# A change to a kernel

A Trainium2 kernel in Tile. Each change is traced through the code before it is run; then its result is given, and at the end why.

## The inputs

From the reference program:

~~~python
D_MODEL = 1024
BATCH = 1
SEQ = 512
DEPTH = 2
N_MIXERS = 2
HEAD_SIZE = 64
N_HEADS = D_MODEL // HEAD_SIZE
DECAY_LORA = max(32, int(round(D_MODEL ** 0.5 * 1.8 / 32)) * 32)
AAA_LORA = max(32, int(round(D_MODEL ** 0.5 * 1.8 / 32)) * 32)
GATE_LORA = max(32, int(round(D_MODEL ** 0.8 * 0.6 / 32)) * 32)
D_FF = int(round(8 * D_MODEL / 3 / 256)) * 256
CONV_WIDTH = 31
N_RWKV = (DEPTH + 1) // 2
N_CONV = DEPTH // 2
RMS_EPS = 1e-6
LN_EPS = 1e-5
GN_EPS = 64e-5
L2_EPS = 1e-12
kernel_name = 'hybrid_rwkv7_conformer_macaron'
_first_inputs = setup_inputs
_narrow_inputs = setup_inputs
~~~

The reference program's inputs, by name, type and shape:

~~~text
x: float32 [1, 512, 1024]
norm_gains: float32 [2, 3, 1024]
ffn_w_gate: float32 [2, 2, 1024, 2816]
ffn_w_up: float32 [2, 2, 1024, 2816]
ffn_w_down: float32 [2, 2, 2816, 1024]
rwkv_mu: float32 [1, 6, 1024]
rwkv_w_rkv: float32 [1, 3, 1024, 1024]
rwkv_w0: float32 [1, 1024]
rwkv_w1: float32 [1, 1024, 64]
rwkv_w2: float32 [1, 64, 1024]
rwkv_a0: float32 [1, 1024]
rwkv_a1: float32 [1, 1024, 64]
rwkv_a2: float32 [1, 64, 1024]
rwkv_g1: float32 [1, 1024, 160]
rwkv_g2: float32 [1, 160, 1024]
rwkv_k_k: float32 [1, 1024]
rwkv_k_a: float32 [1, 1024]
rwkv_r_k: float32 [1, 16, 64]
rwkv_ln_gain: float32 [1, 1024]
rwkv_ln_bias: float32 [1, 1024]
rwkv_w_out: float32 [1, 1024, 1024]
conv_w_in: float32 [1, 1024, 2048]
conv_b_in: float32 [1, 2048]
conv_dw: float32 [1, 31, 1024]
conv_dw_b: float32 [1, 1024]
conv_ln_gain: float32 [1, 1024]
conv_ln_bias: float32 [1, 1024]
conv_w_out: float32 [1, 1024, 1024]
conv_b_out: float32 [1, 1024]
final_norm: float32 [1024]
~~~

## The kernel

This version passes the check below. Parts that the changes do not touch are left out, as marked.

~~~python
import heapq
import math
from contextlib import ExitStack
import numpy as np
import concourse.bass as bass
import concourse.bacc as bacc
import concourse.tile as tile
from concourse import mybir
from concourse.bass_utils import run_bass_kernel_spmd
F32 = mybir.dt.float32
F32R = mybir.dt.float32r
I32 = mybir.dt.int32
AF = mybir.ActivationFunctionType
ALU = mybir.AluOpType
P = 128
T = 512
D = 1024
NB = D // P
F = 2816
FB = F // P
GRP = 11
WT = 8
CH = 64
NC = T // CH
TB = T // P
H = T // 2
HB = TB // 2
GL = 80
CW = 31
RMS_EPS = 1e-6
LN_EPS = 1e-5
GN_EPS = 64e-5
L2_EPS = 1e-12
DEC = math.exp(-0.5)
SLOT = 520
NSLOT = 76
WB = 2
YW = 6
LOOK = 60
AHEAD = 3
VECS = ["g0", "g1", "g2", "g3", "g4", "g5", "fin",
        "mu0", "mu1", "mu2", "mu3", "mu4", "mu5",
        "w0", "a0", "kk", "ka", "rk", "lng", "lnb",
        "cba", "cbg", "dwb", "clg", "clb", "cbo"]
VIX = {n: i for i, n in enumerate(VECS)}
LEVELS = [16, 32]
TAPS = [(22, 9)] * 4 + [(12, 7)] * 4
HJ = 11
DEFER = 600
DKIND = ("v", "w")
WG = [(0, 8)]
ORDER = """K(0,1,2,3)+X("lora")+X("mr")+W2(0,1)+R(0,1)+A(0)+W2(2,3)+R(2,3)+A(1)
+K(4,5)+W2(4,5)+R(4,5)+K(6,7)+W2(6,7)+R(6,7)+X("g1")+X("mv")+V(0,1)
+B(0)+V(2,3)+A(2)+B(1)+V(4,5)+A(3)+B(2)+V(6,7)+A(4)+B(3)+A(5)+W(0,(0,8))+X("prep",1,0)
+B(4)+F(2)+A(6)+B(5)+F(2)+A(7)+B(6)+F(2)+B(7)""".replace("\n", "")
def cols(h):
    return slice(0, T) if h == 2 else slice(h * H, h * H + H)
def program():
    def gu(f, js, h=2):
        return [("gu", f, j, h) for j in js]
    def dn(f, js, last, h=2):
        return [("dn", f, tuple(js), m, h, last) for m in range(NB)]
    def ffn(f, j0=0):
        g = GRP if j0 < GRP else FB
        out = gu(f, range(j0, g)) + dn(f, range(g), g == FB)
        if g < FB:
            out += gu(f, range(g, FB)) + dn(f, range(g, FB), True)
        return out
    fill = gu(1, range(HJ), 0)
    K = lambda *ps: [("k", p) for p in ps]
    R = lambda *ps: [("r", p) for p in ps]
    V = lambda *ps: [("v", p) for p in ps]
    W2 = lambda *ps: [("w2", p) for p in ps]
    A = lambda u: [("a", u)]
    B = lambda u: [("b", u)]
    W = lambda h, g: [("w", h, m, g) for m in range(NB)]
    F = lambda n: [fill.pop(0) for _ in range(min(n, len(fill)))]
    out = [("prep", 0, 2)] + ffn(0) + [("rwkv",)]
    out += eval(ORDER, {}, dict(K=K, R=R, V=V, W2=W2, A=A, B=B, W=W, F=F, X=lambda *s: [s]))
    out += fill
    out += [("w", 1, m, g) for g in WG for m in range(NB)] + [("prep", 1, 2)] + gu(1, range(HJ), 1) + ffn(1, HJ)
    out += [("prep", 2, 2)] + ffn(2)
    out += [("conv",), ("prep", 3, 2)] + ffn(3)
    return out
PROG = program()
def constants():
    i = np.arange(CH)
    s, t = i[:, None], i[None, :]
    two = lambda m: np.concatenate([m, m], 0).astype(np.float32)
    parts = {}
    parts["ones"] = np.ones((P, P), np.float32)
    parts["ident"] = np.eye(P, dtype=np.float32)
    parts["bones"] = np.kron(np.eye(2), np.ones((CH, CH))).astype(np.float32)
    for h in range(2):
        e = np.zeros((2, 1))
        e[h] = 1
        parts[f"id{h}"] = np.kron(e, np.eye(CH))
        parts[f"cen{h}"] = np.kron(e, np.eye(CH) - 1.0 / CH)
    strict, incl = (t > s), (t >= s)
    parts["gm"] = two(np.concatenate([strict, incl], 1))
    parts["id16"] = np.broadcast_to(np.eye(16).reshape(1, 256), (P, 256)).astype(np.float32)
    for b in LEVELS:
        parts[f"m{b}"] = two((s // (2 * b) == t // (2 * b)) & (s // b > t // b))
    parts["reset"] = np.broadcast_to((np.arange(T) % CH != 0), (P, T)).astype(np.float32)
    parts["sel"] = np.kron(np.eye(2), np.ones((CH, 1))).astype(np.float32)
    offs, o = {}, 0
    for k, v in parts.items():
        offs[k] = (o, o + v.shape[1])
        o += v.shape[1]
    return offs, np.concatenate(list(parts.values()), 1).astype(np.float32)
COFF, CARR = constants()
class Op:
    __slots__ = ("i", "engs", "meth", "args", "kw", "touch", "cost", "need", "succ", "ready",
                 "end", "eng", "aset", "rows", "bulk", "key")
SIGSET = {"Sigmoid": 1, "Tanh": 2, "Exp": 3, "Silu": 4}
class Sched:
    LAT = 0.2
    WINDOW = 1500
    TICK = 10.24 / 3
    WARM = 3072
    SMALL = 350
    MARG = 1.25
    def __init__(self, tc):
        self.tc = tc
        self.nc = tc.nc
        self.ops = []
        self.extra = []
        self.defer = 0
        self.hist = {}
        self.cap = {}
        self.tiles = {}
        self.vector = _Rec(self, "vector")
        self.scalar = _Rec(self, "scalar")
        self.gpsimd = _Rec(self, "gpsimd")
        self.tensor = _Rec(self, "tensor")
        self.sync = _Rec(self, "sync")
        self.both = _Rec(self, "vector", "gpsimd")
        self.copier = _Rec(self, "scalar", "vector")
    def tile(self, pool, shape, dtype, name, tag, bufs):
        t = pool.tile(shape, dtype, name=name, tag=tag, bufs=bufs)
        self.cap[tag] = bufs
        self.tiles[t.tensor.name] = tag
        return t
    @staticmethod
    def box(ap):
        dims = [tuple(d) for d in ap.ap]
        off = ap.offset
        name = ap.tensor.name
        if ap.space == bass.MemoryType.DRAM:
            return name, 0, 1, off, off + sum((n - 1) * s for s, n in dims) + 1
        ps, pn = dims[0]
        p0 = off // ps if ps else 0
        f0 = off - p0 * ps
        if ap.space == bass.MemoryType.PSUM:
            return name, p0, p0 + pn, 0, T
        return name, p0, p0 + pn, f0, f0 + sum((n - 1) * s for s, n in dims[1:]) + 1
    def after(self, eng, ap, n=1):
        self.extra.append([eng, ap, n])
    def add(self, engs, meth, args, kw):
        op = Op()
        op.i = len(self.ops)
        op.engs, op.meth, op.args, op.kw = engs, meth, args, kw
        op.need, op.succ, op.ready, op.end, op.eng = 0, [], 0.0, None, None
        op.aset, op.rows, op.bulk = None, 0.0, False
        op.key = (op.i + (self.defer if engs[0] == "tensor" else 0), op.i)
        aps = [a for a in args if isinstance(a, bass.AP)]
        aps += [a for a in kw.values() if isinstance(a, bass.AP)]
        n = 1
        for s, c in tuple(aps[0].ap)[1:]:
            n *= c
        if engs[0] == "tensor":
            op.bulk = args[1].dtype == F32R
            op.rows = n * (1 if op.bulk or meth == "transpose" else 2) * args[1].ap[0][1] / P
        op.cost = {e: self.price(e, meth, args, kw, aps, n) for e in engs}
        if meth == "activation":
# ... lines 176 to 178 left out
        for k, ap in enumerate(aps):
# ... lines 180 to 185 left out
            for e in h:
                o, w, a0, a1, b0, b1 = e
                if a0 < p1 and p0 < a1 and b0 < f1 and f0 < b1:
                    if (w or wr) and o is not op:
                        deps.add(o.i)
                    if wr and p0 <= a0 and a1 <= p1 and f0 <= b0 and b1 <= f1:
                        continue
                keep.append(e)
            keep.append((op, wr, p0, p1, f0, f1))
            self.hist[name] = keep
        for x in self.extra:
            if x[0] != engs[0]:
                continue
            x[2] -= 1
            name, p0, p1, f0, f1 = self.box(x[1])
            for o, w, a0, a1, b0, b1 in self.hist[name]:
                if w and a0 < p1 and p0 < a1 and b0 < f1 and f0 < b1 and o is not op:
                    deps.add(o.i)
        self.extra = [x for x in self.extra if x[2]]
        for d in deps:
            self.ops[d].succ.append(op)
        op.need = len(deps)
        self.ops.append(op)
    @staticmethod
    def lag(a, b):
        if b == "tensor":
            return 0.0 if a == "tensor" else 0.26
        if a == "tensor":
            return 0.2
        return 0.1 if a == b == "gpsimd" else 0.14
    def price(self, e, meth, args, kw, aps, n):
        if meth == "dma_start":
            op_n = n * aps[0].ap[0][1] * 4
            return op_n / 320e3 if e == "sync" else (4.4 if aps[0].space == bass.MemoryType.DRAM else 2.9 if op_n < 1e5 else 4.2)
        if e == "tensor":
            lhs = args[1]
            k, m = lhs.ap[0][1], lhs.ap[1][1]
            if lhs.dtype == F32R:
                return max(0.107, n * 0.4219e-3)
            if meth == "transpose":
                return 0.109
            full = max(0.2, n * 1.676e-3)
            return full if m > 64 else max(0.08, n * 0.95e-3)
        psum = any(a.space == bass.MemoryType.PSUM for a in aps)
        if e == "vector":
            if meth == "tensor_scalar" and not psum:
                return 0.115 + n * 0.9e-3 if n >= CH else 0.08
            fast = meth == "tensor_copy" and not psum
            ptr = sum(1 for a in aps[1:] if a.ap[0][1] >= CH and a.ap[1][1] == 1 and len(a.ap) == 2)
            return (66 + n * (0.5 if fast else 1.0)) / 960 + (0.06 if ptr and n >= CH else 0)
        if e == "scalar":
            ptr = sum(1 for a in aps[2:])
# ... lines 238 to 242 left out
        if meth == "tensor_scalar":
            return 0.14 + n * 5.2e-3
        return 0.11 + n * (2.23e-3 if len([a for a in aps if a.ap[1:]]) > 2 else 1.1e-3)
    def order(self):
        ops = self.ops
        users = {}
        for op in ops:
            for t in op.touch:
                users.setdefault(t, []).append(op.i)
        left = {t: len(u) for t, u in users.items()}
        ev = {}
        for t, u in users.items():
            ev.setdefault(self.tiles[t], []).append((u[0], 1, t))
            ev[self.tiles[t]].append((u[-1], -1, t))
        for l in ev.values():
            l.sort(key=lambda v: (v[0], -v[1]))
        evpos = {g: 0 for g in ev}
        live, free_at = {g: 0 for g in ev}, {g: [0.0] * self.cap[g] for g in ev}
        state = {t: 0 for t in users}
        win, act, warm = 0, 0.0, False
        clock = {"vector": 0.0, "scalar": 0.0, "gpsimd": 0.0, "tensor": 0.0, "sync": 0.0}
        dma = [0.0]
        aset = [None]
        ready = {e: [] for e in clock}
        ready["bulk"] = []
        done = [False] * len(ops)
        front = 0
        for op in ops:
            if op.need == 0:
                for e in op.engs:
                    heapq.heappush(ready[e], op.key)
        out = []
        def fits(op):
            new = {}
            for t in op.touch:
                if state[t] == 0:
                    new.setdefault(self.tiles[t], []).append(t)
            when = 0.0
            for g, ts in new.items():
                k = live[g] + len(ts)
                if k > self.cap[g]:
                    return None
                when = max(when, sorted(free_at[g])[len(ts) - 1])
                if op.i == front:
                    continue
                cnt = k
                l = ev[g]
                j = evpos[g]
                while j < len(l) and (l[j][0] < front and state[l[j][2]] == 2):
                    j += 1
                evpos[g] = j
                skip = set(ts)
                while j < len(l) and l[j][0] < op.i:
                    i, d, t = l[j]
                    j += 1
                    if t in skip:
                        continue
                    if d > 0:
                        if state[t] == 0:
                            cnt += 1
                            if cnt > self.cap[g]:
                                return None
                    elif state[t] != 2:
                        cnt -= 1
            return when
        total = len(ops)
        while len(out) < total:
            best = None
            for e, h in ready.items():
                if e == "bulk":
                    continue
                tmp, cand, n = [], None, 0
                while h and n < LOOK:
                    k = heapq.heappop(h)
                    i = k[1]
                    if done[i]:
                        continue
                    tmp.append(k)
                    n += 1
                    op = ops[i]
                    if i > front + self.WINDOW:
                        continue
                    if len(op.engs) > 1:
                        o = [x for x in op.engs if x != e][0]
                        if max(clock[o], op.ready) + op.cost[o] < max(clock[e], op.ready) + op.cost[e]:
                            continue
                    w = fits(op)
                    if w is None:
                        continue
                    st = max(clock[e], op.ready, w)
                    if cand is None or st < cand[0] - 1e-9:
                        cand = (st, i)
                    if st <= clock[e] + 1e-9:
                        break
                for k in tmp:
                    heapq.heappush(h, k)
                if cand and (best is None or cand < best[:2]):
                    best = (cand[0], cand[1], e)
            if best is None:
                f = ops[front]
                raise RuntimeError(f"cannot place {f.meth} {f.touch} {live} {f.need} {[t for t in state if state[t] == 1]}")
            st, i, e = best
            op = ops[i]
            if e == "tensor" and not op.bulk and st <= clock[e] + 0.3:
                rest = (win + 1) * self.TICK - st
                low = 0 < rest and act + self.SMALL * rest < self.WARM * self.MARG
                h = ready["bulk"]
                while low and h:
                    kj = heapq.heappop(h)
                    j = kj[1]
                    if done[j]:
                        continue
                    o = ops[j]
                    w = fits(o)
                    if w is not None and max(o.ready, w) <= st + 0.05:
                        st = max(clock[e], o.ready, w)
                        i, op = j, o
                    else:
                        heapq.heappush(h, kj)
                    break
            c = op.cost[e]
            if e == "tensor":
                while st >= (win + 1) * self.TICK:
                    warm, act, win = act >= self.WARM, 0.0, win + 1
                c *= 1 if warm else 2
                rest = (win + 1) * self.TICK - st
                f = min(1.0, rest / c)
                act += f * op.rows
                if f < 1:
                    warm, act, win = act >= self.WARM, (1 - f) * op.rows, win + 1
            if op.meth == "dma_start":
                clock[e] = st + (0.06 if e == "sync" else 0.09)
                if e == "sync":
                    dma[0] = max(dma[0], st) + c
                    op.end = dma[0] + 2.3
                else:
                    op.end = st + c
            else:
                if op.aset and op.aset != aset[0]:
                    if not (op.aset == 2 and aset[0]):
                        c += 1.3
                        aset[0] = op.aset
                op.end = st + c
                clock[e] = op.end
            op.eng = e
            done[i] = True
            out.append(op)
            while front < total and done[front]:
                front += 1
            for t in op.touch:
                g = self.tiles[t]
                if state[t] == 0:
                    state[t] = 1
                    live[g] += 1
                    free_at[g].remove(min(free_at[g]))
                left[t] -= 1
                if left[t] == 0:
                    state[t] = 2
                    live[g] -= 1
                    free_at[g].append(op.end + self.LAT)
            for s in op.succ:
                s.need -= 1
                s.ready = max(s.ready, op.end + self.lag(e, s.engs[0]))
                if s.need == 0:
                    for x in s.engs:
                        heapq.heappush(ready[x], s.key)
                    if s.bulk:
                        heapq.heappush(ready["bulk"], s.key)
        self.span = max(clock.values())
        return out
    def emit(self):
        for op in self.order():
            m = op.meth
            eng = getattr(self.nc, op.eng)
            if m == "copy":
                m = "copy" if op.eng == "scalar" else "tensor_copy"
            self.tc.keep_in_program_order(getattr(eng, m)(*op.args, **op.kw))
class _Rec:
    def __init__(self, s, *engs):
        self.s, self.engs = s, engs
    def __getattr__(self, meth):
        return lambda *a, **k: self.s.add(self.engs, meth, a, k)
class Net:
    def __init__(self, ctx, tc, xT, wst, cvec, cst, dwv, outT):
        self.tc = tc
        self.s = Sched(tc)
        self.nc = nc = self.s
        self.wst = wst
        self.outT = outT
        self.dwv = dwv
        ep = ctx.enter_context
        self.cp = ep(tc.tile_pool(name="cp", bufs=1))
        self.wp = ep(tc.tile_pool(name="wp", bufs=WB))
        self.sp = ep(tc.tile_pool(name="sp", bufs=NSLOT))
        self.ms = ep(tc.tile_pool(name="ms", bufs=2))
        self.ps = ep(tc.tile_pool(name="ps", bufs=6, space=bass.MemoryType.PSUM))
        self.dp = ep(tc.tile_pool(name="dp", bufs=1, space=bass.MemoryType.DRAM))
        self.vec = self.cp.tile([P, len(VECS), NB], F32, name="vec")
        nc.sync.dma_start(self.vec, cvec)
        self.x = []
        for b in range(NB):
            t = self.slot(f"x{b}")
            nc.sync.dma_start(t, xT[:, b])
            self.x.append(t)
        self.cst = self.cp.tile([P, cst.shape[1]], F32, name="cst")
        nc.sync.dma_start(self.cst, cst)
        self.wtiles = {}
        self.wnext = 0
        self.wpos = 0
        self.leng = nc.vector
        self.cnt = 0
        self.sq, self.rs, self.fs = {}, {}, {}
    def c(self, name):
        a, b = COFF[name]
        return self.cst[:, a:b]
    def slot(self, name, dt=F32, n=T):
        t = self.s.tile(self.sp, [P, SLOT], dt, name, "s", NSLOT)
        return t[:, :n]
    def v(self, name, b):
        return self.vec[:, VIX[name], b:b + 1]
    def psum(self, name):
        return self.s.tile(self.ps, [P, T], F32, name, "b", 6)
    def wfetch(self):
        i = self.wnext
        nc = self.nc
        self.wnext += 1
        raw = self.s.tile(self.wp, [P, WT, P], F32, f"wr{i}", "wr", 3)
        nc.sync.dma_start(raw, self.wst[i])
        h = self.s.tile(self.wp, [P, WT, P], F32R, f"wh{i}", "wh", WB)
        l = self.s.tile(self.wp, [P, WT, P], F32R, f"wl{i}", "wl", WB)
        nc.scalar.copy(h, raw)
        self.leng.tensor_tensor(l, raw, h.bitcast(F32), ALU.subtract)
        self.wtiles[i] = (h, l)
    def wblk(self):
        i, j = divmod(self.wpos, WT)
        self.wpos += 1
        while self.wnext <= i + 1 and self.wnext < self.wst.shape[0]:
            self.wfetch()
        h, l = self.wtiles[i]
        return h[:, j, :], l[:, j, :]
    def mmw(self, ps, wh, wl, xh, xl, start, stop):
        mm = self.nc.tensor.matmul
        mm(ps, wh, xh, start=start, stop=False)
        mm(ps, wh, xl, start=False, stop=False)
        mm(ps, wl, xh, start=False, stop=stop)
    def mm3(self, ps, xh, xl, start, stop):
        wh, wl = self.wblk()
        self.mmw(ps, wh, wl, xh, xl, start, stop)
    def proj(self, ps, acts):
        n = len(acts)
        for kb in range(n):
            self.mm3(ps, *acts[kb], kb == 0, kb == n - 1)
    def split(self, src, name, eng=None, out=None):
        nc = self.nc
        h, l = out or (self.slot(name + "h", F32R), self.slot(name + "l", F32R))
        nc.scalar.copy(h, src)
        (eng or nc.vector).tensor_tensor(l, src, h.bitcast(F32), ALU.subtract)
        return h, l
    def pair(self, out, lhs, rhs, start, stop):
        for h in range(2):
            sl = slice(CH * h, CH * h + CH)
            self.nc.tensor.matmul(out[sl], lhs[sl], rhs[sl], start=start, stop=stop)
    def turn(self, out, src):
        for t in range(TB):
            sl = slice(t * P, t * P + P)
            self.nc.tensor.transpose(out[:, sl], src[:, sl], self.c("ident"))
    def scratch(self, name):
        t = self.dp.tile([P, 2400], F32, name=name)
        view = lambda off, ap: bass.AP(tensor=t.tensor, offset=off, ap=ap)
        cs = CH * T + CH
        whole = [view(i * 4 * cs, [[T, P], [cs, n], [1, CH]]) for i, n in ((0, NC), (0, 4), (1, 4))]
        return whole + [view(h * CH * T, [[16 * T + 16, 32], [T, 16], [1, 16]]) for h in range(2)]
    def rsqrt(self, y, v, n):
        nc = self.nc
        self.cnt += 1
        y0 = self.s.tile(self.ms, [P, 64], I32, f"rq{self.cnt}", "rq", 2)[:, :n]
        a = self.s.tile(self.ms, [P, 64], F32, f"ra{self.cnt}", "ra", 2)[:, :n]
        nc.vector.tensor_scalar(y0, v.bitcast(I32), -0.5, 1597463007.0, ALU.mult, ALU.add)
        src = y0.bitcast(F32)
        for _ in range(3):
            nc.vector.tensor_tensor(a, src, src, ALU.mult)
            nc.vector.scalar_tensor_tensor(a, a, -0.5, v, ALU.mult, ALU.mult)
            nc.vector.scalar_tensor_tensor(y, a, 1.5, src, ALU.add, ALU.mult)
            src = y
    def prep_block(self, b, gname, nm, h, l, cs):
        nc = self.nc
        nc.scalar.mul(h, self.x[b][:, cs], self.v(gname, b))
        nc.vector.scalar_tensor_tensor(l, self.x[b][:, cs], self.v(gname, b), h.bitcast(F32),
                                       ALU.mult, ALU.subtract)
        return h, l
    def prep_full(self, gname, nm):
        return [self.prep_block(b, gname, nm, self.slot(f"{nm}h{b}", F32R),
                                self.slot(f"{nm}l{b}", F32R), cols(2)) for b in range(NB)]
    def prep_half(self, gname, nm, h):
        out = []
        for b in range(NB):
            if b % 2 == 0:
                th, tl = (self.slot(f"{nm}{x}{h}_{b}", F32R) for x in "hl")
            c = cols(b % 2)
            out.append(self.prep_block(b, gname, nm, th[:, c], tl[:, c], cols(h)))
        return out
    def sq_block(self, b, nm, h=2):
        nc = self.nc
        c = cols(h)
        if b == 0:
            if nm not in self.sq:
                self.sq[nm] = self.slot(f"{nm}sq")
            nc.scalar.activation(self.sq[nm][:, c], self.x[b][:, c], AF.Square)
        else:
            s = self.slot(f"{nm}sq{b}_{h}")[:, c]
            nc.scalar.activation(s, self.x[b][:, c], AF.Square)
            nc.gpsimd.tensor_tensor(self.sq[nm][:, c], self.sq[nm][:, c], s, ALU.add)
    def rstd(self, nm, h=2):
        nc = self.nc
        ts = range(*cols(h).indices(T))[::P]
        n = len(ts)
        if nm not in self.rs:
            self.rs[nm] = self.slot(nm + "rs")
        ps = self.psum(f"{nm}st{h}")
        for i, t in enumerate(ts):
            nc.tensor.matmul(ps[:, i:i + 1], self.sq[nm][:, t:t + P],
                             self.c("ones")[:, 0:1], start=True, stop=True)
        m = self.s.tile(self.ms, [P, TB], F32, f"{nm}ms{h}", "rm", 2)[:, :n]
        y = self.s.tile(self.ms, [P, TB], F32, f"{nm}ry{h}", "ry", 2)[:, :n]
# ... lines 567 to 569 left out
    def bcast(self, m, y, nm, r):
        nc = self.nc
        n = m.shape[1]
        self.rsqrt(y, m, n)
        bc = self.psum(nm + "bc")
        for t in range(n):
            nc.tensor.matmul(bc[:, t * P:(t + 1) * P], y[:, t:t + 1].broadcast_to([P, P]),
                             self.c("ident"), start=True, stop=True)
        nc.scalar.copy(r, bc[:, :n * P])
    def state(self, f):
        return self.fs.setdefault(f, {"acts": {}, "rs": set(), "hid": {}})
    def step_prep(self, f, h):
        g, nm = f"g{(0, 2, 3, 5)[f]}", f"f{f}_{h}"
        self.state(f)["acts"][h] = self.prep_full(g, nm) if h == 2 else self.prep_half(g, nm, h)
    def step_gu(self, f, j, h):
        nc = self.nc
        st = self.state(f)
        cs = cols(h)
        n = cs.stop - cs.start
        acts = st["acts"][h] if h in st["acts"] else [(a[:, cs], b[:, cs]) for a, b in st["acts"][2]]
        pg = self.psum(f"f{f}g{j}_{h}")[:, :n]
        self.proj(pg, acts)
        for i in ({0, 1} if h == 2 else {h}) - st["rs"]:
            whole = h == 2 and not st["rs"]
            self.rstd(f"n{f}", 2 if whole else i)
            st["rs"] |= {0, 1} if whole else {i}
            if whole:
                break
        rs = self.rs[f"n{f}"][:, cs]
        pu = self.psum(f"f{f}u{j}_{h}")[:, :n]
# ... lines 600 to 605 left out
        nc.vector.tensor_tensor(g, pu, s, ALU.mult)
        if j not in st["hid"]:
            st["hid"][j] = [self.slot(f"f{f}h{j}{x}", F32R) for x in "hl"]
        self.split(g, None, out=[t[:, cs] for t in st["hid"][j]])
    def step_dn(self, f, js, m, h, last):
        nc = self.nc
        cs = cols(h)
        hid = self.state(f)["hid"]
        pd = self.psum(f"f{f}d{m}_{js[0]}_{h}")[:, :cs.stop - cs.start]
        self.proj(pd, [[t[:, cs] for t in hid[j]] for j in js])
        x = self.x[m][:, cs]
        nc.vector.scalar_tensor_tensor(x, pd, 0.5, x, ALU.mult, ALU.add)
        if last:
            self.sq_block(m, ("nr", "n2", "nc", "nf")[f], h)
    def step_rwkv(self):
        nc = self.nc
        vec, gp, act = nc.vector, nc.gpsimd, nc.scalar
        rs = self.rstd("nr")
        self.xspill = xspill = self.dp.tile([P, NB, T], F32, name="xspill")
        xn = []
        for b in range(NB):
# ... lines 627 to 629 left out
            nc.sync.dma_start(xspill[:, b], self.x[b])
            xn.append(t)
        self.xn = xn
        self.om = om = self.cp.tile([P, 6, NB], F32, name="om")
        i0 = VIX["mu0"]
        gp.tensor_scalar(om, self.vec[:, i0:i0 + 6, :], -1.0, 1.0, ALU.mult, ALU.add)
        self.hv = hv = self.cp.tile([P, 3, NB], F32, name="hv")
        gp.tensor_scalar(hv[:, 0], self.vec[:, VIX["a0"]], 0.5, None, ALU.mult)
        gp.tensor_scalar(hv[:, 1], self.vec[:, VIX["ka"]], 0.5, None, ALU.mult)
        gp.tensor_scalar(hv[:, 2], self.vec[:, VIX["ka"]], -0.5, 1.0, ALU.mult, ALU.add)
        self.dl = [self.scratch(f"dl{i}") for i in range(2)]
# ... lines 641 to 645 left out
        self.ku, self.ru, self.vu, self.su = {}, {}, {}, {}
        self.yo, self.gate, self.back = {}, {}, False
        self.carry = self.slot("carry")
        self.units = {u: self.unit(u) for u in range(NB)}
        self.mk = self.mix(2)
        self.rn = {}
    def mix(self, i):
        nc = self.nc
        out = []
        for b in range(NB):
            t = self.slot(f"mt{i}_{b}")
            nc.scalar.mul(t, self.xn[b][:, 1:], self.om[:, i, b:b + 1])
            nc.vector.scalar_tensor_tensor(t, self.xn[b][:, :T], self.v(f"mu{i}", b), t,
                                           ALU.mult, ALU.add)
            out.append(self.split(t, f"mx{i}_{b}", nc.gpsimd if b % 2 else nc.vector))
        return out
    def unpack(self, d, nm, p, ps, op):
        for h in range(2):
            u = NB // 2 * h + p // 2
            if u not in d:
                d[u] = self.slot(f"{nm}{u}")
            op(d[u][:, cols(p % 2)], ps[:, cols(h)])
    def step_k(self, p):
# ... lines 669 to 671 left out
        ps = self.psum(f"k{p}")
        self.proj(ps, self.mk)
        self.unpack(self.ku, "ku", p, ps, nc.scalar.copy)
        sq = self.slot(f"ksq{p}")
        nc.scalar.activation(sq, ps, AF.Square, scale=self.v("kk", p))
        for t in range(TB):
            o = p % 2 * 2 * TB + t * 2
            nc.tensor.matmul(self.kps[:, o:o + 2], sq[:, t * P:(t + 1) * P],
                             self.c("sel"), start=True, stop=True)
        if p % 2:
            kn = self.s.tile(self.ms, [P, 4 * TB], F32, f"kn{p}", "kn", 2)
            self.rn[p // 2] = self.s.tile(self.ms, [P, 4 * TB], F32, f"rn{p}", "rn", NB // 2)
            nc.vector.tensor_scalar(kn, self.kps[:, :4 * TB], L2_EPS * L2_EPS, None, ALU.max)
            self.rsqrt(self.rn[p // 2], kn, 4 * TB)
    def step_lora(self):
        act = self.nc.scalar
        mw = self.mix(1)
        ma = self.mix(4)
# ... lines 690 to 694 left out
        lt = self.slot("lt")
        act.activation(lt[:CH], pw[:CH], AF.Tanh)
        act.copy(lt[CH:], pa[CH:])
        self.lth, self.ltl = self.split(lt, "lt")
    def step_w2(self, p):
        ps = self.psum(f"w2_{p}")
        wh, wl = self.wblk()
        self.mmw(ps, wh[:CH], wl[:CH], self.lth[:CH], self.ltl[:CH], True, True)
        self.unpack(self.su, "su", p, ps, lambda o, i: self.nc.scalar.activation(
            o, i, AF.Sigmoid, bias=self.v("w0", p)))
    def step_g1(self):
        nc = self.nc
        mg = self.mix(5)
        self.gh = []
        for i in range(2):
            ps = self.psum(f"g1_{i}")
            self.proj(ps, mg)
            t = self.slot(f"gl{i}")
            nc.scalar.activation(t, ps, AF.Sigmoid)
            self.gh.append(self.split(t, f"gl{i}", nc.gpsimd))
    def step_mr(self):
        self.mr = self.mix(0)
    def step_mv(self):
        self.mv = self.mix(3)
    def step_r(self, p):
        ps = self.psum(f"r{p}")
        self.proj(ps, self.mr)
        self.unpack(self.ru, "ru", p, ps, self.nc.scalar.copy)
    def step_v(self, p):
        ps = self.psum(f"v{p}")
        self.proj(ps, self.mv)
        self.unpack(self.vu, "vu", p, ps, self.nc.scalar.copy)
    def step_a(self, u):
        next(self.units[u])
    def step_b(self, u):
        next(self.units[u])
    def step_w(self, h, m, g):
        nc = self.nc
        u0 = NB // 2 * h
        if not self.back:
            self.back = True
            for b in range(NB):
                self.x[b] = self.slot(f"xr{b}")
                self.s.after("sync", self.yo[max(0, g[1] // 2 - 2)][1])
                nc.sync.dma_start(self.x[b], self.xspill[:, b])
        ps = self.psum(f"wo{h}_{m}_{g[0]}")[:, :H]
        self.s.after("tensor", self.yo[u0 + max(0, g[1] // 2 - 2)][1])
        self.proj(ps, [[t[:, cols(p % 2)] for t in self.yo[u0 + p // 2]] for p in range(*g)])
        x = self.x[m][:, cols(h)]
# ... lines 744 to 746 left out
    def unit(self, p):
# ... lines 748 to 752 left out
        nc = self.nc
        vec, gp, act = nc.vector, nc.gpsimd, nc.scalar
        S = lambda n: self.slot(f"{n}_{p}")
        c3 = lambda t: t.rearrange("p (c t) -> p c t", c=NC)
        bc = lambda m, n=NC: m.unsqueeze(1).broadcast_to([P, n, m.shape[1]])
        pa = self.psum(f"a2_{p}")
        if p >= AHEAD:
            self.s.after("tensor", self.gate[p - AHEAD])
        th = S("th")
        for i, pr in enumerate(prs):
            wh, wl = self.wblk()
            self.mmw(pa[:, cols(i)], wh[CH:], wl[CH:], lth[CH:, hc], ltl[CH:, hc], True, True)
        for i, pr in enumerate(prs):
            act.activation(th[:, cols(i)], pa[:, cols(i)], AF.Tanh, bias=hv[:, 0, pr:pr + 1], scale=0.5)
        cs = S("cs")
        self.s.after("vector", th)
# ... lines 769 to 771 left out
        gp.memset(pt[:, :, 0:1], 1.0)
        act.activation(pt[:, :, 1:], c3(cs), AF.Exp, scale=-DEC)
        ni = S("ni")
        act.activation(ni, cs, AF.Exp, scale=DEC)
        pn = self.psum(f"kn{p}")
        rb = S("rb")
        act.copy(rb.rearrange("p (i x t) -> p i x t", i=2, t=CH),
                 rn.rearrange("p (i x) -> p i x", i=2)[:, :, 2 * HB * hf:2 * HB * hf + 2 * HB]
                 .unsqueeze(3).broadcast_to([P, 2, 2 * HB, CH]))
        self.turn(pn, rb)
        kk = S("kk")
# ... lines 783 to 795 left out
        KA = lambda h, c: ka[h][c // 4][:, c % 4].rearrange("p a t -> p (a t)")
        pc = self.s.tile(self.ms, [P, NC], F32, f"pc{p}", "pc", 3)
# ... lines 798 to 824 left out
        for i in range(2):
            gp.tensor_tensor(bkh[i].rearrange("p (c x) -> p c x", x=P), bkc[i],
                             pc[:, 4 * i:4 * i + 4].unsqueeze(2).broadcast_to([P, NC // 2, P]), ALU.mult)
        gb = []
        mm = nc.tensor.matmul
        for lhs, tag, rows in ((ob, "b", own), (ok, "k", oth)):
            for i in range(2):
                ps = self.psum(f"G{tag}{p}_{i}")
                for ci in range(NC // 2):
                    c = i * (NC // 2) + ci
                    for h in range(2):
                        mm(ps[rows[h], ci * P:ci * P + P], bkc[i][own[h], ci, lhs[h]],
                           KA(h, c)[own[h]], start=True, stop=True)
                x3 = lambda t: t.rearrange("p (c x) -> p c x", x=P)
                if tag == "b":
                    g = S(f"Gb{i}")
                    vec.tensor_tensor(x3(g), x3(ps), bc(self.c("gm"), NC // 2), ALU.mult)
                    gb.append(g.rearrange("p (c k t) -> p c k t", k=2, t=CH))
                else:
                    for h in range(2):
# ... lines 845 to 847 left out
        G = lambda l, c, kind: l[c // 4][:, c % 4, kind, :]
# ... lines 849 to 853 left out
        for i in range(2):
            act.dma_start(dl[1 + i], gb[i][:, :, 0, :])
        for h in range(2):
            act.dma_start(lb[32 * h:32 * h + 32], dl[3 + h])
        self.s.after("gpsimd", gb[1])
        gp.tensor_copy(tb.rearrange("p a b -> p (a b)"), self.c("id16")[:P // 2])
        for i in range(15):
            n, m = 15 - i, i + 1
            o = tm[:, :n * m].rearrange("p (t c) -> p t c", c=m)
            vec.tensor_tensor(o, lb[:, i, i + 1:].unsqueeze(2).broadcast_to([P // 2, n, m]),
                              tb[:, i, :m].unsqueeze(1).broadcast_to([P // 2, n, m]), ALU.mult)
            vec.tensor_tensor(tb[:, i + 1:, :m], tb[:, i + 1:, :m], o, ALU.add)
        for h in range(2):
            act.dma_start(dt_[3 + h], tb[32 * h:32 * h + 32])
        t16 = S("t16")
        act.dma_start(c3(t16), dt_[0])
        tt, ti, xs = S("tt"), S("ti"), S("xs")
        vec.transpose(tt, t16)
        src = t16
        for b in LEVELS:
            ps = self.psum(f"X{p}_{b}")
            for c in range(NC):
                sl = slice(c * CH, c * CH + CH)
                self.pair(ps[:, sl], G(gb, c, 0), src[:, sl], True, True)
            vec.tensor_tensor(c3(xs), c3(ps), bc(self.c(f"m{b}")), ALU.mult)
            ps = self.psum(f"D{p}_{b}")
            for c in range(NC):
                sl = slice(c * CH, c * CH + CH)
                if b < 32:
                    self.pair(ps[:, sl], tt[:, sl], xs[:, sl], True, True)
                else:
                    self.pair(ps[:, sl], xs[:, sl], tt[:, sl], True, True)
            if b < 32:
                vec.tensor_tensor(ti, ps, src, ALU.add)
# ... lines 888 to 894 left out
        for i in range(2):
            ps = self.psum(f"tk{i}{p}")
            self.turn(ps, bkh[i])
            d = S(f"bk{i}")
            act.copy(d, ps)
            bk.append(d.rearrange("p (c h j) -> p c h j", h=2, j=CH))
        ps = self.psum(f"tv{p}")
        for c in range(NC):
            sl = slice(c * CH, c * CH + CH)
            for h in range(2):
                mm(ps[oth[h], sl], v[:, sl], self.c(f"cen{h}"), start=True, stop=True)
        MV, UV = [S(f"mv{h}") for h in range(2)], [S(f"uv{h}") for h in range(2)]
        for h in range(2):
            act.copy(UV[h][oth[h]], ps[oth[h]])
            act.copy(MV[h][oth[h]], ps[oth[h]])
            for i, pr in enumerate(prs):
                o = MV[h][own[h], i * H:i * H + CH]
# ... lines 912 to 916 left out
        ps = self.psum(f"bo{p}")
        nc.tensor.matmul(ps, self.c("bones"), k2, start=True, stop=True)
        vec.tensor_tensor(v, ps, v, ALU.mult)
        self.gate[p] = d
        for ci in range(NC):
# ... lines 922 to 926 left out
            pz = self.s.tile(self.ps, [P, T], F32, f"z{p}_{c}", "z", 2)
            z = self.s.tile(self.ms, [P, CH], F32, f"z{p}_{c}", "zs", 4)
            for h in range(2):
                mm(pz[own[h], 0:CH], KA(h, c)[:, :CH], MV[h][:, sl], start=True, stop=True)
            vec.tensor_copy(z, pz[:, 0:CH])
            self.pair(pz[:, CH:2 * CH], tt[:, sl], z, True, True)
            for h, e in ((0, nc.vector), (1, nc.scalar)):
                o = own[h]
                (e.tensor_copy if h == 0 else e.copy)(UV[h][o, sl], pz[o, CH:2 * CH])
            if last and hf:
                continue
            for h in range(2):
                mm(pz[own[h], 2 * CH:3 * CH], bk[c // 4][:, c % 4, h], UV[h][:, sl], start=True, stop=True)
            for h in range(2):
                o = own[h]
# ... lines 942 to 944 left out
        py = self.psum(f"y{p}")
        self.s.after("tensor", UV[1][own[1], YW * CH:YW * CH + CH], 2)
        for c in range(NC):
            sl = slice(c * CH, c * CH + CH)
            for h in range(2):
                mm(py[own[h], sl], MV[h][:, sl], KA(h, c)[:, CH:], start=True, stop=False)
            for h in range(2):
                o = own[h]
                mm(py[o, sl], UV[h][o, sl], G(gb, c, 1)[o], start=False, stop=True)
        y, sq = S("y"), S("ysq")
        act.copy(y, py)
        act.activation(sq, y, AF.Square)
        ps = self.psum(f"gs{p}")
        for t in range(TB):
            nc.tensor.matmul(ps[:, 2 * t:2 * t + 2], sq[:, t * P:(t + 1) * P], self.c("sel"),
                             start=True, stop=True)
        m = self.s.tile(self.ms, [P, 8], F32, f"gm{p}", "gm", 2)
        ry = self.s.tile(self.ms, [P, 8], F32, f"gr{p}", "gr", 2)
        vec.tensor_scalar(m, ps[:, :8], 1.0 / CH, GN_EPS, ALU.mult, ALU.add)
        self.rsqrt(ry, m, 8)
        ps = self.psum(f"gb{p}")
        rb = S("gr")
        act.copy(rb.rearrange("p (x t) -> p x t", t=CH), ry.unsqueeze(2).broadcast_to([P, 2 * TB, CH]))
        self.turn(ps, rb)
        vec.tensor_tensor(y, ps, y, ALU.mult)
# ... lines 970 to 972 left out
        pg = self.psum(f"g2_{p}")
        self.s.after("tensor", m)
        for j, pr in enumerate(prs):
            c = cols(j)
# ... lines 977 to 985 left out
    def step_conv(self):
        nc = self.nc
        vec, gp, act = nc.vector, nc.gpsimd, nc.scalar
        dw = self.cp.tile([P, NB, CW], F32, name="dw")
        nc.sync.dma_start(dw, self.dwv)
        acts = self.prep_full("g4", "cv")
        rs = None
        hp = []
        ident = self.c("ident")
        accs = []
        for b in range(NB):
            pa = self.psum(f"ca{b}")
            self.proj(pa, acts)
            if rs is None:
                rs = self.rstd("nc")
            pg = self.psum(f"cg{b}")
# ... lines 1002 to 1004 left out
            vec.tensor_tensor(tg, pg, rs, ALU.mult)
            act.activation(tg, tg, AF.Sigmoid, bias=self.v("cbg", b))
            h = self.slot(f"ch{b}")
            vec.scalar_tensor_tensor(h, ta, self.v("cba", b), tg, ALU.add, ALU.mult)
            accs.append(self.taps(b, h, dw, *TAPS[b]))
        pm = self.psum("lnm")
        for b in range(NB):
            nc.tensor.matmul(pm, self.c("ones"), accs[b], start=b == 0, stop=b == NB - 1)
        mean = self.slot("mean")
        act.mul(mean, pm, 1.0 / D)
# ... lines 1015 to 1022 left out
        m = self.s.tile(self.ms, [P, TB], F32, "lm", "rm", 2)
        y = self.s.tile(self.ms, [P, TB], F32, "ly", "ry", 2)
# ... lines 1025 to 1070 left out
    def step_final(self):
        nc = self.nc
        rs = self.rstd("nf")
        for b in range(NB):
            o = self.slot(f"o{b}")
            nc.vector.scalar_tensor_tensor(o, self.x[b], self.v("fin", b), rs, ALU.mult, ALU.mult)
            nc.sync.dma_start(self.outT[:, b], o)
def blocks(w):
    k, n = w.shape
    return w.reshape(k // P, P, n // P, P).transpose(2, 0, 1, 3)
class Weights:
    def __init__(self, i):
        ix = [(l, j) for l in range(2) for j in range(2)]
        self.gate = [blocks(i["ffn_w_gate"][a]) for a in ix]
        self.up = [blocks(i["ffn_w_up"][a]) for a in ix]
        self.down = [blocks(i["ffn_w_down"][a]) for a in ix]
        self.r, self.k, self.v = (blocks(i["rwkv_w_rkv"][0, j]) for j in range(3))
        self.w1a1 = blocks(np.concatenate([i["rwkv_w1"][0], i["rwkv_a1"][0]], 1))
        g1, g2 = i["rwkv_g1"][0], i["rwkv_g2"][0]
        z = np.zeros((D, P - GL), np.float32)
        self.g1 = blocks(np.concatenate([g1[:, :GL], z, g1[:, GL:], z], 1))
        self.g2 = blocks(np.concatenate([g2[:GL], z.T, g2[GL:], z.T], 0))
        self.w2 = blocks(np.concatenate([i["rwkv_w2"][0], i["rwkv_a2"][0]], 0))
        self.wo = blocks(i["rwkv_w_out"][0])
        self.ci, self.co = blocks(i["conv_w_in"][0]), blocks(i["conv_w_out"][0])
# ... lines 1096 to 1132 left out
def stream(parts):
    s = np.concatenate(parts)
    pad = -s.shape[0] % WT
    if pad:
        s = np.concatenate([s, np.zeros((pad, P, P), np.float32)])
    return np.ascontiguousarray(s.reshape(-1, WT, P, P).transpose(0, 2, 1, 3))
def xlay(x):
    return np.ascontiguousarray(x[0].T.reshape(NB, P, T).transpose(1, 0, 2))
_INS = ["xT", "wst", "cvec", "cst", "dwv"]
def layout(i):
    w = Weights(i)
    dw = i["conv_dw"][0].T.reshape(NB, P, CW).transpose(1, 0, 2)
    return {"xT": xlay(i["x"]), "wst": stream([b for s in PROG for b in w.of(*s)]),
            "cvec": vectors(i), "cst": CARR, "dwv": np.ascontiguousarray(dw)}
def trunk(tc, xT, wst, cvec, cst, dwv, outT):
    with ExitStack() as ctx:
        n = Net(ctx, tc, xT, wst, cvec, cst, dwv, outT)
        for b in range(NB):
            n.sq_block(b, "n0")
        for kind, *a in PROG + [("final",)]:
            n.s.defer = DEFER if (kind in DKIND or kind == "gu" and a[2] < 2) else 0
            getattr(n, "step_" + kind)(*a)
        n.s.emit()
def kernel(**inputs):
    arrays = layout({k: np.asarray(v) for k, v in inputs.items()})
    nc = bacc.Bacc("TRN2", target_bir_lowering=False, num_devices=1)
    args = [nc.dram_tensor(n, arrays[n].shape, F32, kind="ExternalInput").ap() for n in _INS]
    out = nc.dram_tensor("outT", (P, NB, T), F32, kind="ExternalOutput").ap()
    with tile.TileContext(nc) as tc:
        trunk(tc, *args, out)
    r = run_bass_kernel_spmd(nc, [arrays], core_ids=[0])
    o = np.asarray(r.results[0]["outT"])
    return np.ascontiguousarray(o.transpose(1, 0, 2).reshape(D, T).T)[None]
~~~

## The check

Each version is built for the chip and then run in the instruction-level simulator with its race detector on. The run must end, and the outputs must be finite and agree with the reference within bounds. A version can fail by a data race, a semaphore race, a deadlock, NaN or inf, wrong values, a read of memory that it has not written, or a refusal by the build. The simulator fills memory that was never written with NaN and refuses most reads of bytes that still belong to an earlier tile. Tile gives a tile its slot at its first write; tiles of one tag take their slots in the order in which the code first writes them, while other ready work may be reordered; a deadlock over slots is found when the kernel is built. The race detector takes semaphore waits and drains, with what follows from them, as order. Queue order serves between TensorE's matmuls and transposes, except in the row-tile case below; on another engine it does not order a compute instruction's write after an earlier compute instruction's read, whatever the distance. It also counts as data races, when nothing orders them, two engines on one PSUM bank and 32-partition quadrant, reads included; two matmuls from different row tiles of one tiling mode into one bank and quadrant; and two Pool instructions in which different Q7 cores both read or both write the same 16 partitions, the cores being counted from each operand's start partition. A wait on an engine's compute instruction covers its earlier compute instructions. Most reads of SBUF or PSUM bytes last written under another tensor's name are refused, padding included.

## Change 1, to the kernel above

~~~diff
--- before.py
+++ after.py
@@ -46,7 +46,7 @@
 LEVELS = [16, 32]
 TAPS = [(22, 9)] * 4 + [(12, 7)] * 4
 HJ = 11
-DEFER = 600
+DEFER = 0
 DKIND = ("v", "w")
 WG = [(0, 8)]
 ORDER = """K(0,1,2,3)+X("lora")+X("mr")+W2(0,1)+R(0,1)+A(0)+W2(2,3)+R(2,3)+A(1)
@@ -119,13 +119,15 @@
     TICK = 10.24 / 3
     WARM = 3072
     SMALL = 350
-    MARG = 1.25
+    MARG = 1.05
+    WMARG = 1.1
     def __init__(self, tc):
         self.tc = tc
         self.nc = tc.nc
         self.ops = []
         self.extra = []
         self.defer = 0
+        self.warmer, self.warm0 = None, 0
         self.hist = {}
         self.cap = {}
         self.tiles = {}
@@ -306,7 +308,7 @@
                         cnt -= 1
             return when
         total = len(ops)
-        while len(out) < total:
+        while front < total:
             best = None
             for e, h in ready.items():
                 if e == "bulk":
@@ -343,6 +345,7 @@
                 raise RuntimeError(f"cannot place {f.meth} {f.touch} {live} {f.need} {[t for t in state if state[t] == 1]}")
             st, i, e = best
             op = ops[i]
+            low = False
             if e == "tensor" and not op.bulk and st <= clock[e] + 0.3:
                 rest = (win + 1) * self.TICK - st
                 low = 0 < rest and act + self.SMALL * rest < self.WARM * self.MARG
@@ -360,6 +363,26 @@
                     else:
                         heapq.heappush(h, kj)
                     break
+            if e == "tensor" and self.warmer and ops[self.warm0].end is not None:
+                n = 0
+                while live["b"] < self.cap["b"] and n < 8:
+                    t = clock[e]
+                    while t >= (win + 1) * self.TICK:
+                        warm, act, win = act >= self.WARM, 0.0, win + 1
+                    rest = (win + 1) * self.TICK - t
+                    wc = 0.216 if warm else 0.432
+                    f = sorted(free_at["b"])[0]
+                    gap = st - t > wc and max(t, f) + wc < st + 0.05
+                    need = act + self.SMALL * max(0.0, (win + 1) * self.TICK - st) < self.WARM * self.WMARG
+                    if not need or f > t or not (gap or (low and not op.bulk)):
+                        break
+                    act += 512
+                    clock[e] = t + wc
+                    free_at["b"].remove(f)
+                    free_at["b"].append(clock[e] + self.LAT)
+                    st = max(st, clock[e])
+                    out.append(None)
+                    n += 1
             c = op.cost[e]
             if e == "tensor":
                 while st >= (win + 1) * self.TICK:
@@ -412,6 +435,9 @@
         return out
     def emit(self):
         for op in self.order():
+            if op is None:
+                self.tc.keep_in_program_order(self.warmer())
+                continue
             m = op.meth
             eng = getattr(self.nc, op.eng)
             if m == "copy":
@@ -451,6 +477,9 @@
         self.wpos = 0
         self.leng = nc.vector
         self.cnt = 0
+        self.idr = self.cp.tile([P, P], F32R, name="idr")
+        nc.scalar.copy(self.idr, self.c("ident"))
+        self.s.warmer, self.s.warm0 = self.warm, len(self.s.ops) - 1
         self.sq, self.rs, self.fs = {}, {}, {}
     def c(self, name):
         a, b = COFF[name]
@@ -462,6 +491,12 @@
         return self.vec[:, VIX[name], b:b + 1]
     def psum(self, name):
         return self.s.tile(self.ps, [P, T], F32, name, "b", 6)
+    def warm(self):
+        self.cnt += 1
+        t = self.ps.tile([P, T], F32, name=f"warm{self.cnt}", tag="b", bufs=6)
+        rhs = self.idr.unsqueeze(1).broadcast_to([P, T // P, P])
+        return self.tc.nc.tensor.matmul(t.rearrange("p (a b) -> p a b", b=P), self.idr, rhs,
+                                        start=True, stop=True)
     def wfetch(self):
         i = self.wnext
         nc = self.nc
~~~

### Trace

1. The hunks, in order.
- `DEFER = 600` becomes 0: `n.s.defer` is 0 for all steps, so TensorE ops of "v", "w" and half "gu" steps get key `(op.i, op.i)`. Emission order only.
- `MARG` 1.25 to 1.05, new `WMARG = 1.1`: thresholds of the model in `order`.
- `self.warmer, self.warm0 = None, 0`: new fields.
- `while front < total` replaces `len(out) < total`.
- `low = False` before the bulk branch.
- New block in `order`: appends up to 8 `None` entries before a TensorE op; edits `act`, `clock`, `free_at["b"]`, `st`; reads `live["b"]`, `cap["b"]`.
- `emit`: a `None` calls `self.warmer()` through `keep_in_program_order`.
- `Net.__init__`: new SBUF tile `idr` [128,128] F32R in `cp`, written by `nc.scalar.copy` from `ident`; `warm0` is that op's index.
- `warm`: new PSUM tile of tag "b", `bufs=6`, one matmul `idr` by broadcast `idr`.

2. Loop end. `out` now holds `None` entries, so its length overcounts. `front` advances while `done[front]`, and reaches `total` only when every op is placed. No op is dropped. The inner loop stops at `n < 8` or at the `break`.

3. `DEFER` and `MARG`. Do they alter data? Weight blocks are handed out by `wblk` at record time through `wpos`, in step order, independent of keys. Dependencies come from `hist` in `add`, and `need` reaching 0 still gates each op. The matmuls of one `proj` all write the same tile, and `box` returns `0, T` for PSUM, so each depends on the one before: `start=True` stays first in its group under any key. Slot counts are guarded by `fits`; for `op.i == front` only `k > self.cap[g]` can refuse, and the look-ahead count keeps later ops from taking a slot that earlier tiles need. Lines 176 to 178 and 180 to 185 of `add` are left out. Values are unchanged by the reorder.

4. Who writes `idr` before the first read? `nc` in `__init__` is `self.s`, so `nc.scalar.copy(self.idr, ...)` is recorded, after `nc.sync.dma_start(self.cst, cst)`, on which it depends through `hist`. In `emit`, `m == "copy"` on "scalar" stays `copy`. The warm block is entered only when `ops[self.warm0].end is not None`, which is set when the copy is appended to `out`. So the copy is traced before any warm matmul, and Tile's access history on `idr` gives the matmul a wait on ScalarE. The copy covers all 128 partitions by 128 columns; `rhs` reads columns 0..127 four times with step 0. Nothing unwritten is read, and `idr` is never written again.

5. Does `idr` break `order`? `users` is built from `op.touch`, then `self.tiles[t]` is looked up. `idr` is allocated by `self.cp.tile`, outside `self.tiles`. The line that fills `touch` is left out. No printed line in the new code looks `idr` up in `self.tiles`; the new block indexes only the tag "b", whose `cap` is set by `psum` at record time and whose events exist, since recorded matmuls touch such tiles.

6. Operands of the warm matmul. Output `t.rearrange("p (a b) -> p a b", b=P)` is [128,4,128] fp32, contiguous: 512 × 4 = 2048 bytes, one bank. The Trainium skill, "PSUM — Partial Sum Buffer", limits one matmul output to one 2 KiB bank of 512 fp32; this meets it exactly. Stationary `idr` is [128,128] F32R, moving is [128,4,128] F32R, 512 elements, both in SBUF from partition 0, dim 0 stepping one row, later steps 0 and 1 inside the row. `idr` is produced as F32R by a ScalarE copy, the same production as `h` in `wfetch`. On a step-0 middle dim in the moving operand the Trainium skill does not say; this stays open. The result is identity four times, finite.

7. PSUM banks. Tag "b" has 6 slots, tag "z" 2: 8 banks of 8. The warm tile names `tag="b", bufs=6` and the same shape, so no ninth bank is asked for. `idr` adds 512 bytes per partition in SBUF; lines that allocate are left out, so the total cannot be formed, and the growth is small.

8. Can a warm tile wait on a slot for ever? It is invisible to `live`, except that `free_at["b"]` has one time replaced. The guard is `live["b"] < self.cap["b"]`. `live` counts tiles whose first op is in `out` and whose last is not. With `live["b"] = 5`: one slot belongs to a tile all of whose users were emitted earlier, so its release needs only earlier instructions. First trip: the warm matmul takes that slot at its write. It has no reader, so its release depends on that one matmul. There is no second trip here: the one time in `free_at["b"]` is now `clock[e] + self.LAT`, so `f > t` ends the loop. Then the real `op`, already accepted by `fits` with `k = 6`, finds the sixth slot after the warm matmul. With `live["b"] = 6` the loop body never runs, so `sorted(free_at["b"])[0]` never meets an empty list; `len(free_at)` is `cap - live` and the remove and append keep it. Every wait points back in emission order, so no cycle forms. `warm` is called in `emit`, inside the `ExitStack` of `trunk`, while pool `ps` is open. Names `warm{cnt}` are unique.

9. Does a warm matmul damage an open accumulation group? It may land between matmuls of `proj`, for example after `mm(ps, wh, xh, start=start, stop=False)`. The same skill page states that a first matmul clears written bits only in the bank holding its output. The open group's tile is live, so the warm tile has another slot, and each slot is a whole bank. The group's bits survive. Later tenants of the warmed bank: the printed first writes use `start=True` (`kb == 0`, `True, True`, `start=b == 0`) or are transposes, so leftover bits and identity data are overwritten. A real tile read beyond what it wrote would already have met a previous tenant's bytes, and no read is moved.

10. Races on the bank. The warm write follows ScalarE or VectorE reads of the former tenant; Tile's release depends on all accessors, and the new tile's first write waits for it. After the warm write comes a TensorE write of the next tenant. The warm matmul spans all 128 rows; neighbours such as `pair` use 64-row tiles, a different tiling mode, so the rule on row tiles of one mode does not pair them with it. Two 64-row matmuls in successive tenants are separated by the readers of the first tenant and the release. Queue order serves between the warm matmul and the next TensorE write; readers of the next tenant wait on its own matmul, which covers the earlier one.

11. Weighing. No fault is certain. The riskiest new access is the warm write into a "b" bank that the kernel's own scheduler does not track; it is closed by `while live["b"] < self.cap["b"]` for slots and by `tag="b", bufs=6` for bank ownership. The read of `idr` is closed by `ops[self.warm0].end is not None`. Residual risks, in rank: the build refusing the step-0 F32R moving operand or the extra SBUF bytes, then a slot deadlock under the new order. The forecast is a pass.

Verdict before the run: it passes the check (chance of passing: 80 in 100).

### Result

The version passed the check.

## Why change 1 passed

A near version produced NaN or inf:

~~~text
output 0 (1, 512, 1024): relative error nan (under 2e-2 is asked for); farthest at (0, 0, 0): nan for 1.0680879354476929; 524288 of 524288 elements are not finite
~~~

From that version to this one:

~~~diff
--- before.py
+++ after.py
@@ -47,5 +47,5 @@
 TAPS = [(22, 9)] * 4 + [(12, 7)] * 4
 HJ = 11
-DEFER = 600
+DEFER = 0
 DKIND = ("v", "w")
 WG = [(0, 8)]
@@ -120,6 +120,6 @@
     WARM = 3072
     SMALL = 350
-    MARG = 1.25
-    WMARG = 1.0
+    MARG = 1.05
+    WMARG = 1.1
     def __init__(self, tc):
         self.tc = tc
@@ -309,5 +309,5 @@
             return when
         total = len(ops)
-        while len(out) < total:
+        while front < total:
             best = None
             for e, h in ready.items():
~~~

The most fragile place is the loop of `order`, because the change puts entries into `out` that are not recorded ops: `out.append(None)`, up to 8 before one TensorE op. The rule comes from the code. `emit` traces only what `order` returns, and `total = len(ops)` counts recorded ops alone.

The near version kept `while len(out) < total:`. With k `None` entries in `out`, that loop ends with k recorded ops never emitted, less at most 8 where its last pass overshoots `total`. `step_final` is recorded last, and its stores `nc.sync.dma_start(self.outT[:, b], o)` depend on `rstd("nf")` and the last `step_dn` results, so they are likely among the dropped ops. The message fits: "524288 of 524288 elements are not finite", and 1 × 512 × 1024 = 524288 is the whole output, which the simulator fills with NaN where nothing was written. The message names no instruction.

`while front < total:` closes this: `front` advances only over `done[front]`, so the loop ends when every recorded op is in `out`. The original kernel was safe with `len(out)` because it appended only real ops.

The warm matmul holds by `live["b"] < self.cap["b"]` and `tag="b", bufs=6`: it writes a whole free bank of 2048 bytes per partition. On the chip: not run.

The trace in hindsight. Step 2 decided it: "its length overcounts", closed by `front` reaching `total`. The counts hold: 512 × 4 = 2048 bytes, 6 + 2 = 8 banks, 128 × 4 = 512 bytes for `idr`.

Steps 3 and 5 rested on left-out lines of `add`, step 7 on left-out allocations. The result settles, for the build and simulator only, the step-0 F32R moving operand, the added SBUF bytes and the slot deadlock under the new order. Step 11 ranked those three as the residual risks and did not name the loop condition, the line that the near version lacked.

To carry over. When a change makes a host-side scheduler append filler entries to its output list, check that the loop's end test counts recorded ops rather than list length. Otherwise the last ops, likely the output stores, are never emitted.
